# A change to a kernel

A Trainium2 kernel in raw Bass. Each change is traced through the code before it is run; then its result is given, and at the end why.

## The inputs

From the reference program:

~~~python
D_MODEL = 1024
BATCH = 1
SEQ = 256
DEPTH = 2
N_MIXERS = 2
N_A = (DEPTH + 1) // 2
N_B = DEPTH // 2
EPS = 1e-6
M_HEADS = 8
M_DV = D_MODEL // M_HEADS
M_DK = M_DV // 2
M_CHUNK = 128
GATE_CAP = 15.0
A_IN = 2 * M_HEADS * M_DK + 2 * D_MODEL + 2 * M_HEADS
G_CHUNK = 128
G_FFN = 4 * D_MODEL
G_HALF = G_FFN // 2
G_GROUP = 128
G_GROUPS = G_HALF // G_GROUP
FFN_HIDDEN = 4 * D_MODEL
DEPTH_2 = 1
CHUNK = 64
Q_BLOCK = 128
ATT_HEADS = 8
ATT_HEAD_DIM = 64
ATT_WIDTH = ATT_HEADS * ATT_HEAD_DIM
IDX_HEADS = 8
IDX_DIM = 64
TOPK_MAX = 256
REL_BUCKETS = 32
REL_MAX_DIST = 1024
CONV_CH = 512
CONV_WIDTH = 31
N_BRANCH = 2
PEER_HEADS = 8
N_KEYS = 128
N_EXPERTS = N_KEYS * N_KEYS
PEER_QDIM = 256
PEER_HALF = PEER_QDIM // 2
PEER_TOPK = 16
PEER_TOKEN_BLOCK = 128
PLE_DIM = 256
IN_WIDTHS = (ATT_WIDTH, ATT_WIDTH, ATT_WIDTH, IDX_HEADS * IDX_DIM, IDX_DIM, IDX_HEADS, 2 * CONV_CH, N_BRANCH * D_MODEL)
_drawn_inputs = setup_inputs
def setup_inputs(seed=0):
    out = dict(first_inputs(seed))
    for name, value in second_inputs(seed + 1).items():
        if name != "x":
            out[name + "_2"] = value
    return out
def setup_inputs(seed=0):
    import zlib
    import numpy as np
    out = dict(_drawn_inputs(seed))
    spreads = {}
    factors = {'b_b_in': 3.69,
     'b_ln_b': 4.771,
     'rel_bias_2': 3.916,
     'b_gate_2': 7.805,
     'q_norm_g_2': 6.201,
     'k_norm_g_2': 6.072,
     'conv_b_2': 3.092,
     'conv_ln_b_2': 4.4,
     'ple_norm_g_2': 7.224}
    for name, (base, spread) in spreads.items():
        noise = np.random.default_rng([zlib.crc32(name.encode()), seed]).standard_normal(out[name].shape)
        drawn = base * np.exp(spread * noise) if base else spread * noise
        out[name] = __import__('jax').numpy.asarray(drawn.astype(out[name].dtype))
    for name, factor in factors.items():
        out[name] = (out[name] * factor).astype(out[name].dtype)
    return out
~~~

## The kernel

This version passes the check below. Parts that the changes do not touch are left out, as marked.

~~~python
from contextlib import ExitStack
import concourse.bass as bass
from concourse import mybir
ALU = mybir.AluOpType
ACT = mybir.ActivationFunctionType
F32 = mybir.dt.float32
F32R = mybir.dt.float32r
U32 = mybir.dt.uint32
AX_X = mybir.AxisListType.X
P = 128
TOK = 256
TT = TOK // P
D = 1024
DC = D // P
H = 8
DK, DV = 64, 128
# ... lines 17 to 32 left out
RING = 4
HALF = 2048
GBUF = 16
HEADS = 2
SLICE = HEADS * PK
# ... lines 38 to 45 stand in the diff
         "out")
WIDE = ("a_v", "a_o", "a_out", "b_v", "qkv", "out")
LONG = {"down0": 4, "down1": 4, "b_out": 2}
FEWER = {"down0": 2, "down1": 2, "b_out": 2, "att": 2, "conv": 2}
BLOCKS = [(name, FEWER.get(name, n)) for name, n in UNITS]
ADA = {"ada0a": (0, 0), "ada0b": (0, 4), "ada0c": (0, 6), "ada0d": (0, 8), "ada0e": (0, 10), "ada1a": (1, 0),
       "ada1b": (1, 2), "ada1c": (1, 4), "ada1d": (1, 8), "ada1e": (1, 10), "ada1f": (1, 6)}
# ... lines 53 to 63 left out
    out["end"] = at
    return out
# ... lines 66 to 72 stand in the diff
        if name in AHEAD:
            later, count = AHEAD[name]
# ... lines 75 to 78 left out
ORDER = ring_order()
RAW = {slot: h for h, slot in enumerate(ORDER)}
PAIRED = [RAW[name, 2 * i] for name, n in UNITS if name in COLUMNS for i in range(n)]
FIRST = ("a_qk", "up0", "b_u", "up1", "qi")
RAW_OF = [RAW[name, i] for name, n in UNITS if name in SPLIT for i in range(2 * n)]
X_SPLIT = ["norm0", "norm1", "norm2", "norm3", "norm4"]
X_MIXED = ["mix_a", "mix_c"]
POSTS = ["a_out", "down0", "b_out", "down1"]
def signal(name, i):
    units = {"down0": 4, "down1": 4, "b_out": 2, "att": 0.5, "conv": 0.5}.get(name, 1)
    halves = int(2 * units * (i + 1))
    if name in SPLIT:
        return "split_used", SPLIT0[name] + halves
    h = RAW[name, halves - 1]
    return f"raw_free{h % RING}", h // RING + 1
# ... lines 94 to 108 left out
        nb, s = divmod(j, 2 * parts)
# ... lines 110 to 121 left out
def build(nc, A, out):
    with ExitStack() as ctx:
# ... lines 124 to 128 left out
        def sb(name, shape, dt=F32):
            return ctx.enter_context(nc.sbuf_tensor(name, shape, dt))
        ring = sb("ring", [P, RING, HALF])
        modf = sb("mod", [P, 10 * D])
        xs = sb("xs", [P, TT, D])
        with ExitStack() as whole:
            arena = whole.enter_context(nc.sbuf_tensor("arena", [P, 12808], F32))
            ybuf = whole.enter_context(nc.sbuf_tensor("ybuf", [P, TT, D], F32))
            hT = whole.enter_context(nc.sbuf_tensor("hT", [P, DC, TOK], F32))
# ... lines 138 to 145 left out
        cB = sb("cB", [P, DC, P])
        with ExitStack() as dense:
            whi, wlo = [dense.enter_context(nc.sbuf_tensor(name, [P, 2, HALF], F32R)) for name in ("whi", "wlo")]
# ... lines 149 to 206 left out
        vtok = carve(arena, 2048, (TT, H, DV))
# ... lines 208 to 291 left out
        G = ctx.enter_context(nc.psum_tensor("G", [P, 2, 2, 512], F32))
# ... lines 293 to 296 left out
        raw_full = [sem(f"raw_full{i}") for i in range(RING)]
        raw_free = [sem(f"raw_free{i}") for i in range(RING)]
        hi_done, split_used = sem("hi_done"), sem("split_used")
        g_free = [sem("g_free0"), sem("g_free1")]
# ... lines 301 to 304 left out
        def block_done(eng, name, i):
            what, count = signal(name, i)
            eng.wait_ge(sem(what), count)
            return BLOCK0[name] + i
        def read_out(eng, name, i):
            b = BLOCK0[name] + i
            eng.wait_ge(g_free[b % 2], b // 2 + 1)
# ... lines 312 to 314 left out
        def Gc(b):
            return G[:, b, :, :].rearrange("p a (c n) -> p (a c) n", n=TOK)
# ... lines 317 to 319 left out
        def _(sp):
            sp.dma_start(ccol, A["c"]).then_inc(sem("l_c"), 16)
            for h, (name, j) in enumerate(ORDER):
                if h - RING in PAIRED:
                    sp.wait_ge(raw_free[(h + 1) % RING], (h - 3) // RING + 1)
                    sp.sem_inc(raw_free[h % RING], 1)
                if name in COLUMNS and RAW[name, j - j % 2] % RING == RING - 1:
                    j = j + 1 - 2 * (j % 2)
                if h >= RING:
                    sp.wait_ge(raw_free[h % RING], h // RING)
                dst = ring[:, h % RING, :]
                if name in LONG or name in WIDE:
                    dst = dst.rearrange("p (h n) -> p h n", h=2)
                sp.dma_start(dst, slot_source(A["wpack"], name, j)).then_inc(raw_full[h % RING], 16)
# ... lines 334 to 341 left out
        @block.gpsimd
# ... lines 343 to 353 stand in the diff
                    r = 2 * DC * (2 * l + k)
# ... lines 355 to 362 left out
            read_out(pool, "ada0a", 1)
# ... lines 364 to 376 left out
            pool.wait_ge(sem("rel_out"), 16)
# ... lines 378 to 388 stand in the diff
            for k in range(2):
# ... lines 390 to 401 stand in the diff
            pool.wait_ge(sem("dots_done"), 3)
# ... lines 403 to 425 left out
        def _(act):
# ... lines 427 to 431 left out
            made = [0]
            def split_high(q, raw):
                act.wait_ge(raw_full[raw % RING], 16 * (raw // RING + 1))
                if q >= 2:
                    act.wait_ge(split_used, q - 1)
                nc.scalar.activation(whi[:, q % 2, :], ring[:, raw % RING, :], ACT.Copy).then_inc(hi_done, 1)
            def split_one(name, unit, half):
                q = made[0]
                assert q == SPLIT0[name] + 2 * unit + half
                split_high(q, RAW_OF[q])
                made[0] += 1
            def split(name, unit):
                for half in range(2):
                    split_one(name, unit, half)
            def x_high(name):
                for g in range(4):
                    n = TURN0[name] + g
                    act.wait_ge(t_free[n % 2], n // 2 + 1)
                    nc.scalar.activation(hTh[:, 2 * g:2 * g + 2, :], hT[:, 2 * g:2 * g + 2, :],
                                         ACT.Copy).then_inc(sem("x_high"), 1)
            def mixed_high(name):
                for g in range(4):
                    n = TURN0[name] + g
                    act.wait_ge(t_ready, n + 1)
                    nc.scalar.activation(hTh[:, 2 * g:2 * g + 2, :].rearrange("p c n -> p (c n)"), T[:, n % 2, :],
                                         ACT.Copy).then_inc(sem("mixed_high"), 1)
            def norm(n):
# ... lines 459 to 464 left out
                else:
                    for t in range(TT):
                        act.wait_ge(sem(("x_begun", "x_ready")[t]), n)
# ... lines 468 to 474 stand in the diff
                for t in range(TT):
# ... lines 476 to 480 left out
                for t in range(TT):
                    nc.scalar.activation(ybuf[:, t, :], xs[:, t, :], ACT.Copy,
                                         scale=rstd[:, t:t + 1]).then_inc(sem("norm_xhat"), 1)
                split_one(FIRST[n], 0, 0)
                x_high(f"norm{n}")
                split_one(FIRST[n], 0, 1)
            def post(name):
                p, parts = POSTS.index(name), LONG.get(name, 0)
                def y_square(nb, t, b):
                    if p + nb:
                        act.wait_ge(sem("y_square"), 4 * p + 2 * nb + t - 1)
                    nc.scalar.activation(junk[:, 512 * t:512 * t + 512], G[:, b % 2, t, :], ACT.Square,
                                         accum_out=ssy[:, nb, t:t + 1]).then_inc(sem("y_square"), 1)
# ... lines 494 to 499 stand in the diff
                            act.wait_ge(sem("y_row"), 3 * p + 2)
# ... lines 501 to 506 left out
            def ffn(f):
                for u in range(8):
                    split(*((f"up{f}", u + 1) if u < 7 else (f"down{f}", 0)))
                    b = block_done(act, f"up{f}", u)
                    if u >= 2:
                        act.wait_ge(sem("f_low"), 8 * f + u - 1)
                    nc.scalar.activation(fsq[:, u % 2, :, :], Gc(b % 2), ACT.Relu).then_inc(g_free[b % 2], 1)
                    act.wait_ge(sem("f_square"), 8 * f + u + 1)
                    nc.scalar.activation(fhT[:, 4 * u:4 * u + 4, :], fsq[:, u % 2, :, :],
                                         ACT.Copy).then_inc(sem("f_high"), 1)
# ... lines 517 to 519 left out
            norm(0)
            split("a_qk", 1)
# ... lines 522 to 526 left out
            for n, (dst, scale) in enumerate(((qT, 1.0), (kT, DK ** -0.5))):
                if n == 1:
                    split("a_v", 0)
# ... lines 530 to 549 stand in the diff
            for nb in range(2):
                b = block_done(act, "a_o", nb)
                nc.scalar.activation(osig[:, :, nb * 512:(nb + 1) * 512], G[:, b % 2, :, :],
                                     ACT.Sigmoid).then_inc(g_free[b % 2], 1)
# ... lines 554 to 556 left out
            split_one("a_out", 0, 0)
            mixed_high("mix_a")
            split_one("a_out", 0, 1)
            split("a_out", 1)
            post("a_out")
            norm(1)
            ffn(0)
            norm(2)
            act.wait_ge(sem("l_small"), 80)
            for u in range(4):
                split("b_u" if u < 3 else "b_v", (u + 1) % 4)
                b = block_done(act, "b_u", u)
                for c in range(4):
                    ins = nc.scalar.activation(uT[:, 4 * u + c, :], Gc(b % 2)[:, c, :], ACT.Gelu,
                                               bias=bucol[:, 4 * u + c:4 * u + c + 1])
                ins.then_inc(g_free[b % 2], 1)
# ... lines 573 to 585 stand in the diff
                    act.wait_ge(sem("gated"), 2 * r + t + 1)
                    nc.scalar.activation(uhT[part], uT[part], ACT.Copy).then_inc(sem("u_high"), 1)
            post("b_out")
            norm(3)
            ffn(1)
            norm(4)
            split("glu", 0)
            b = block_done(act, "qi", 0)
            nc.scalar.activation(qiT, Gc(b % 2), ACT.Copy).then_inc(g_free[b % 2], 1)
# ... lines 595 to 604 left out
            split("glu", 1)
            b = block_done(act, "glu", 0)
            nc.scalar.activation(aT, Gc(b % 2), ACT.Copy).then_inc(g_free[b % 2], 1)
            rectify(0)
            split("qkv", 0)
            b = block_done(act, "glu", 1)
            nc.scalar.activation(gsig, Gc(b % 2), ACT.Sigmoid).then_inc(g_free[b % 2], 1)
            rectify(1)
            for n, dst in enumerate((qtok, ktok, vatt)):
                if n < 2:
                    split("qkv", n + 1)
# ... lines 616 to 621 left out
                b = block_done(act, "qkv", n)
                nc.scalar.activation(dst, G[:, b % 2, :, :], ACT.Copy).then_inc(g_free[b % 2], 1)
                if n == 0:
                    rectify(2)
            def gate_sigmoid(nb):
                b = block_done(act, "gates", nb)
                nc.scalar.activation(gates[:, :, nb * 512:(nb + 1) * 512], G[:, b % 2, :, :],
                                     ACT.Sigmoid).then_inc(g_free[b % 2], 1)
# ... lines 630 to 651 left out
            def first_head():
                act.wait_ge(sem("head_made"), 1)
                nc.scalar.activation(pqT[:, 0:2, 0:P], M8[:, 4:6, :], ACT.Copy).then_inc(sem("head_query"), 1)
# ... lines 655 to 658 left out
            def queries(e):
                if e < 2:
                    act.wait_ge(sem("query_made"), e + 1)
                else:
                    h = 2 * UNIT0["peer_q"] + (1, 3, 4, 5, 6, 7)[e - 2]
                    act.wait_ge(raw_free[h % RING], h // RING + 1)
# ... lines 665 to 670 left out
                nc.scalar.activation(dst, src.rearrange("p (c n) -> p c n", n=P if e < 4 else TOK),
                                     ACT.Copy).then_inc(sem("query_read"), 1)
# ... lines 673 to 737 left out
        def _(pe):
            def raw(h):
                pe.wait_ge(raw_full[h % RING], 16 * (h // RING + 1))
                return ring[:, h % RING, :].rearrange("p (k n) -> p k n", k=DC)
            def block_free(b):
                if b >= 2:
                    pe.wait_ge(g_free[b % 2], b // 2)
# ... lines 745 to 748 left out
            def wide(b, q, k0, lhs_hi, lhs_lo, first, last):
                wh, wl = [buf[:, q % 2, :].rearrange("p (h k n) -> p h k n", h=2, k=4) for buf in (whi, wlo)]
                for t in range(TT):
                    dst = G[:, b % 2, t, :].rearrange("p (h n) -> p h n", h=2)
# ... lines 753 to 757 left out
            def rows(b, half, w, xT, first=True, last=True):
                for c in range(2):
                    ins = product(G[:, b % 2, half, c * TOK:(c + 1) * TOK], lambda k: w[:, k, c * P:(c + 1) * P],
                                  lambda k: xT[:, k, :], first, last)
# ... lines 762 to 769 stand in the diff
                        raw(h + half)
                    s = h % RING
                    w = (ring[:, s:s + 2, :] if s < RING - 1 else ring[:, 0:RING:RING - 1, :]).rearrange("p s (k c n) -> p s k c n", k=DC, c=2)
                    for k in range(DC):
                        for j in range(4):
                            r = slice(32 * j, 32 * j + 32)
                            dst = G[r, b % 2, 0, 0:P].rearrange("p (s c n) -> p s c n", s=2, c=2)
                            ins = nc.tensor.matmul(dst, cB[:, k, 0:32], w[:, :, k, :, r], start=(k == 0), stop=(k == DC - 1))
                    ins.then_inc(raw_free[(h + 1) % RING], 1)
            def split_half(b, half, q, ready=None):
                wh, wl = [buf[:, q % 2, :].rearrange("p (k n) -> p k n", k=DC) for buf in (whi, wlo)]
                for piece in range(2):
                    dst = G[:, b % 2, half, piece * TOK:(piece + 1) * TOK]
# ... lines 783 to 797 left out
            def simple(kind, xT, name, n=None, u0=0, ready=None):
                for i in range(u0, u0 + (n or dict(UNITS)[name])):
                    b = BLOCK0[name] + i
                    block_free(b)
                    for half in range(2):
                        h = RAW[name, 2 * i + half]
                        if name in SPLIT:
                            pe.wait_ge(raw_free[h % RING], h // RING + 1)
                            q = SPLIT0[name] + 2 * i + half
                            if kind is rows:
                                split_half(b, half, q, ready if half + i == 0 else None)
                            else:
                                if ready and i == 0:
                                    ready(2 * half)
                                    ready(2 * half + 1)
                                wide(b, q, 4 * half, lambda t, k: hTh[:, k, t * P:(t + 1) * P],
                                     lambda t, k: hTl[:, k, t * P:(t + 1) * P], half == 0, half == 1)
                        else:
                            kind(b, half, raw(h), xT).then_inc(raw_free[h % RING], 1)
# ... lines 817 to 820 left out
            def long_sum(name, nb, lhs_hi, lhs_lo, ready):
                b, slots = BLOCK0[name] + nb, 2 * LONG[name]
                block_free(b)
                for s in range(slots):
                    h, q = RAW[name, nb * slots + s], SPLIT0[name] + nb * slots + s
                    pe.wait_ge(raw_free[h % RING], h // RING + 1)
# ... lines 827 to 848 left out
            def norm(n):
# ... lines 850 to 854 left out
                for g in range(4):
                    turn(f"norm{n}", g, [scaled(t, c) for c in (2 * g, 2 * g + 1) for t in range(TT)])
# ... lines 857 to 860 left out
            pe.wait_ge(sem("cB"), 1)
            modulation_columns("ada0a")
# ... lines 863 to 867 left out
            norm(0)
            simple(rows, hT, "a_qk", 1, ready=x_split("norm0"))
            spare("gates")
            pe.wait_ge(sem("l_wgate"), 16)
            for t in range(TT):
                for k in range(DC):
                    ins = nc.tensor.matmul(M[:, 0, 16 * t:16 * t + 16], hT[:, k, t * P:(t + 1) * P], wgate[:, k, :],
                                           start=(k == 0), stop=(k == DC - 1))
            ins.then_inc(m_ready, 1)
            simple(rows, hT, "a_qk", 1, 1)
# ... lines 878 to 883 left out
            simple(wide, hT, "a_v", 1)
            for t in range(TT):
                spare("rb", t)
                pe.wait_ge(sem("diag"), t + 1)
                for g in range(2):
                    ins = nc.tensor.matmul(M[:, g, :], ones[:, :],
# ... lines 890 to 898 stand in the diff
            turn("k_tok", 0, [flipped(kT[:, c, 0:P]) for c in range(4)])
            for t in range(TT):
# ... lines 901 to 905 left out
                ins.then_inc(m_ready, 1)
# ... lines 907 to 913 stand in the diff
            spare("c_loc")
            for c in range(4):
                ins = nc.tensor.matmul(M[:, c // 2, (c % 2) * 256:(c % 2) * 256 + 256], kw[:, c * P:(c + 1) * P],
                                       vtok[:, 0, 2 * c:2 * c + 2, :].rearrange("p h e -> p (h e)"),
# ... lines 918 to 925 left out
            def pv(t):
                spare(f"pv{t}")
                for n in (TURN0["scoreT"] + 2 * t, TURN0["scoreT"] + 2 * t + 1):
                    pe.wait_ge(t_free[n % 2], n // 2 + 1)
# ... lines 930 to 938 stand in the diff
                                       start=True, stop=True)
            ins.then_inc(m_ready, 1)
            turned("n_loc", 1)
# ... lines 942 to 949 stand in the diff
            modulation_columns("ada1b")
            def ffn(f):
                simple(rows, hT, f"up{f}", 2, ready=x_split(f"norm{2 * f + 1}"))
                h0, q0, b0 = RAW[f"up{f}", 2] - 2, SPLIT0[f"up{f}"], BLOCK0[f"up{f}"]
                with pe.Fori(1, 4) as i:
                    for u in range(2):
                        pe.wait_ge(g_free[u], i + (b0 + u) // 2)
                        for half in range(2):
                            h = h0 + 2 * u + half
                            pe.wait_ge(raw_free[h % RING], i + (h // RING + 1))
# ... lines 960 to 963 left out
            norm(1)
            ffn(0)
            simple(modulation, cB, "ada1c", 1)
            norm(2)
            simple(modulation, cB, "ada1c", 1, 1)
            simple(rows, hT, "b_u", ready=x_split("norm2"))
# ... lines 970 to 977 left out
            def mixed_tokens(r):
                spare("sv", r)
                pe.wait_ge(sem("v_normed"), 2 * r + 1)
                for j in range(8):
                    g = 8 * r + j
                    ins = nc.tensor.matmul(M8[:, j, :], vsg[:, 0, g * P:(g + 1) * P], wsT[:, g, :], start=True, stop=True)
                ins.then_inc(m_ready, 1)
                pe.wait_ge(sem("v_normed"), 2 * r + 2)
                for half in range(2):
                    turn("svT", 2 * r + half, [(lambda dst, g=g: nc.tensor.matmul(dst, vsg[:, 1, g * P:(g + 1) * P], wsT[:, g, :],
                                                                                  start=True, stop=True))
                                               for g in range(8 * r + 4 * half, 8 * r + 4 * half + 4)])
            ws_sums(0)
            simple(wide, hT, "b_v", 2)
# ... lines 992 to 1001 stand in the diff
            modulation_columns("ada1f")
            norm(3)
            ffn(1)
            norm(4)
            simple(rows, hT, "qi", ready=x_split("norm4"))
            spare("kiwi")
            pe.wait_ge(sem("l_kiwi"), 16)
            for k in range(DC):
                nc.tensor.matmul(M[:, 0, 0:TOK], wkiwi[:, k, 0:2 * AH], hT[:, k, :], start=(k == 0), stop=(k == DC - 1))
            for t in range(TT):
                for k in range(DC):
                    ins = nc.tensor.matmul(M[:, 1, H * t:H * t + H], hT[:, k, t * P:(t + 1) * P],
                                           wkiwi[:, k, 2 * AH:], start=(k == 0), stop=(k == DC - 1))
            ins.then_inc(m_ready, 1)
            for i, (t, h0, nh) in enumerate(((0, 0, 8), (1, 0, 4), (1, 4, 4))):
                simple(*((rows, hT, "glu", 1, 0), (rows, hT, "glu", 1, 1), (wide, hT, "qkv", 1, 0))[i])
                if i == 0:
                    pe.wait_ge(m_free, SPARE0["kiwi"] + 1)
                    read_out(pe, "qi", 0)
# ... lines 1021 to 1028 left out
            simple(wide, hT, "qkv", 2, 1)
            pe.wait_ge(sem("l_bgate"), 16)
            def gate_product(nb):
                b = BLOCK0["gates"] + nb
                block_free(b)
                for half in range(2):
                    h, c0 = 2 * (UNIT0["gates"] + nb) + half, 512 * nb + 256 * half
                    w = raw(h)
                    for t in range(TT):
                        dst = G[:, b % 2, t, 256 * half:256 * (half + 1)]
                        nc.tensor.matmul(dst, ones[0:1, :], bgrow[0:1, c0:c0 + 256], start=True, stop=False)
                        ins = product(dst, lambda k: hT[:, k, t * P:(t + 1) * P], lambda k: w[:, k, :], False)
                    ins.then_inc(raw_free[h % RING], 1)
# ... lines 1042 to 1088 left out
            for name, xT in (("att", attT), ("conv", cT)):
# ... lines 1090 to 1094 left out
                for nb in range(2):
# ... lines 1096 to 1103 left out
                    ins.then_inc(raw_free[h % RING], 1)
# ... lines 1105 to 1132 left out
            def release(ins, slot):
                ins.then_inc(raw_free[(2 * UNIT0["peer_q"] + slot) % RING], 1)
# ... lines 1135 to 1222 left out
        def _(dve):
# ... lines 1224 to 1238 left out
            def block_read(ins, name, i):
                ins.then_inc(g_free[(BLOCK0[name] + i) % 2], 1)
# ... lines 1241 to 1244 left out
            made = [0]
            def split_low(q, raw):
                dve.wait_ge(hi_done, q + 1)
                V.tensor_tensor(wlo[:, q % 2, :], ring[:, raw % RING, :], whi[:, q % 2, :].bitcast(F32),
                                ALU.subtract).then_inc(raw_free[raw % RING], 1)
            def split_one(name, unit, half):
                q = made[0]
                assert q == SPLIT0[name] + 2 * unit + half
                split_low(q, RAW_OF[q])
                made[0] += 1
# ... lines 1255 to 1264 stand in the diff
                        V.tensor_tensor(hTl[:, c, :], hT[:, c, :], hTh[:, c, :].bitcast(F32),
                                        ALU.subtract).then_inc(sem("x_low"), 1)
            def turned_in(name):
                for g in range(4):
                    n = TURN0[name] + g
                    dve.wait_ge(sem("mixed_high"), 4 * X_MIXED.index(name) + g + 1)
                    V.tensor_tensor(hTl[:, 2 * g:2 * g + 2, :].rearrange("p c n -> p (c n)"), T[:, n % 2, :],
                                    hTh[:, 2 * g:2 * g + 2, :].rearrange("p c n -> p (c n)").bitcast(F32),
                                    ALU.subtract).then_inc(t_free[n % 2], 1)
            def modulations(name, units=(0, 1)):
                l, first = ADA[name]
                dve.wait_ge(sem(f"l_mod{l}"), 32)
                for i in units:
                    b = block_done(dve, name, i)
                    part = mod_part(l, first // 2)[:, i * 512:(i + 1) * 512]
                    block_read(V.tensor_tensor(part, part, G[:, b % 2, 0, :], ALU.add), name, i)
                for i in units:
                    read_out(dve, name, i)
            def pick_columns(name, i):
                l, first = ADA[name]
                b = block_done(dve, name, i)
                m, half = (first + i) // 2, (first + i) % 2
                block_read(V.tensor_tensor(picked, G[:, b % 2, 0, 0:P].rearrange("p (c n) -> p c n", c=4),
                                           bcast(eye32, 1, 4), ALU.mult), name, i)
                read_out(dve, name, i)
                link(V.tensor_reduce(mcol[:, l, m - m // 3, 4 * half:4 * half + 4], picked, AX_X, ALU.add))
            def bias_columns(name):
                l, first = ADA[name]
                m = first // 2 - first // 6
                part = slice(m, m + dict(UNITS)[name] // 2)
                link(V.tensor_tensor(mcol[:, l, part, :], mcol[:, l, part, :], bcol[:, l, part, :], ALU.add))
            def columns(name):
                for i in range(dict(UNITS)[name]):
                    pick_columns(name, i)
                bias_columns(name)
# ... lines 1300 to 1307 left out
            def norm(n, filler=None):
# ... lines 1309 to 1313 left out
                elif n < 5:
                    for t in range(TT):
# ... lines 1316 to 1323 left out
                        if filler and filler != "ada1c":
                            pick_columns(filler, t)
                        elif filler and t == 1:
# ... lines 1327 to 1333 stand in the diff
                        src = T[:, p, (c % 2) * TOK:(c % 2 + 1) * TOK]
                        if n < 4:
                            ins = V.tensor_scalar(hT[:, c, :], src, scol[:, n, c:c + 1],
                                                  mcol[:, n // 2, 2 * (n % 2), c:c + 1], ALU.mult, ALU.add)
                        else:
# ... lines 1339 to 1347 stand in the diff
                else:
                    for g in range(4):
                        evac(g)
                    reciprocal()
            def y_rows(p, nb):
                name, part = POSTS[p], slice(nb * 512, (nb + 1) * 512)
                b = block_done(dve, name, nb)
                row = mod_part(p // 2, 3 * (p % 2) + 2)[:, part]
                y = ybuf if p == 0 else y2
                for t in (nb, 1 - nb):
                    if (nb, t) != (1, 1):
                        dve.wait_ge(sem("y_square"), 4 * p + 2 * nb + t + 1)
                    ins = V.tensor_tensor(y[:, t, part], G[:, b % 2, t, :], row, ALU.mult)
# ... lines 1361 to 1363 left out
                        ins.then_inc(sem("y_row"), 1)
# ... lines 1365 to 1370 stand in the diff
                y = ybuf if p == 0 else y2
# ... lines 1372 to 1381 left out
            def squares(f):
                for u in range(8):
                    sq, part = fsq[:, u % 2, :, :], slice(4 * u, 4 * u + 4)
                    split(*((f"up{f}", u + 1) if u < 7 else (f"down{f}", 0)))
# ... lines 1386 to 1388 left out
                    V.tensor_tensor(flT[:, part, :], sq, fhT[:, part, :].bitcast(F32), ALU.subtract).then_inc(sem("f_low"), 1)
            def long_lows(name, j0, j1):
                for j in range(j0, j1):
                    split_one(name, j // 2, j % 2)
# ... lines 1393 to 1398 left out
            V.tensor_copy(cB[:, :, :], bcast(cact, 2, P)).then_inc(sem("cB"), 1)
            dve.wait_ge(sem("l_consts"), 16)
            link(V.tensor_reduce(eye32, ident.rearrange("p (g i) -> p i g", g=4), AX_X, ALU.add))
            for i in range(4):
                pick_columns("ada0a", i)
# ... lines 1404 to 1406 left out
            bias_columns("ada0a")
# ... lines 1408 to 1411 left out
            norm(0)
            split("a_qk", 1)
# ... lines 1414 to 1421 left out
            split_one("a_v", 0, 0)
            spare_done("cum")
            spare_read(V.tensor_copy(gcum, M[:, 0, 0:32].rearrange("p (t a n) -> p t a n", t=TT, a=2)), "cum")
            link(V.tensor_tensor(gr, gii, gcum[:, :, 0, :], ALU.subtract))
# ... lines 1426 to 1440 stand in the diff
            link(V.tensor_scalar(nmx, mx, -1.0, None, ALU.mult))
            link(V.tensor_tensor(dif, mprev, mx, ALU.subtract))
# ... lines 1443 to 1453 stand in the diff
            for t in range(TT):
# ... lines 1455 to 1461 left out
            for t in range(TT):
# ... lines 1463 to 1465 left out
                spare_read(V.tensor_tensor(d, MP, d, ALU.mult), "score", t)
# ... lines 1467 to 1473 stand in the diff
            spare_read(V.tensor_copy(cbd[DK:P, :, DV:], m4[DK:P, :, DV:]), "c_loc")
            p = turn_done("n_loc", 0)
            t4 = T[:, p, :].rearrange("p (c n) -> p c n", c=4)
# ... lines 1477 to 1487 stand in the diff
            p = turn_done("qn", 0)
            V.tensor_copy(qnv.rearrange("p (c n) -> p c n", c=4),
                          T[:, p, :].rearrange("p (c n) -> p c n", c=4)[:, :, 0:2]).then_inc(t_free[p], 1)
# ... lines 1491 to 1498 stand in the diff
            link(V.scalar_tensor_tensor(out=dabs, in0=den, scalar=-1.0, in1=den, op0=ALU.mult, op1=ALU.max))
# ... lines 1500 to 1502 left out
            for t in range(TT):
                link(V.tensor_tensor(decT[:, t, :, :], dec[:, t, :, :], dec[:, t, :, :], ALU.mult))
# ... lines 1505 to 1511 stand in the diff
                link(V.tensor_tensor(hfac[:, t, :], hfac[:, t, :], dinv[:, t, :], ALU.mult))
# ... lines 1513 to 1519 stand in the diff
            split("a_out", 1)
# ... lines 1521 to 1525 left out
            norm(1, "ada1b")
            squares(0)
            long_lows("down0", 2, 10)
            y_rows(1, 0)
            long_lows("down0", 10, 16)
            scale_column(1, 0)
            post(1)
            norm(2, "ada1c")
            dve.wait_ge(sem("l_ws"), 16)
            V.tensor_tensor(wsT, wsT, bcast(upper, 1, GG), ALU.mult).then_inc(sem("ws_masked"), 1)
            for u in (1, 2, 3):
                split("b_u", u)
            split("b_v", 0)
# ... lines 1539 to 1549 left out
                for t in range(TT):
                    V.bn_stats(bst[:, t, nb, :], vsg[:, t, nb * 512:(nb + 1) * 512]).then_inc(sem("v_stats"), 1)
# ... lines 1552 to 1557 stand in the diff
                if nb:
                    statistics(nb - 1)
# ... lines 1560 to 1565 left out
            pick_columns("ada1d", 0)
            dve.wait_ge(sem("ln_std"), 1)
            link(V.reciprocal(lnr, lnstd))
            for r in range(2):
                for t in range(TT):
                    v = vsg[:, t, r * D:(r + 1) * D]
                    V.tensor_scalar(v, v, mv[:, t, 0:1], lnr[:, t:t + 1], ALU.subtract, ALU.mult).then_inc(sem("v_normed"), 1)
# ... lines 1573 to 1579 stand in the diff
                for j in range(8):
                    g = 8 * r + j
# ... lines 1582 to 1602 left out
            def gated_low(t, r):
                c = slice(8 * r, 8 * r + 8)
# ... lines 1605 to 1621 stand in the diff
            long_lows("b_out", 6, 8)
            gain_row(1, 1)
            post(2)
            norm(3, "ada1f")
            squares(1)
            long_lows("down1", 2, 10)
            y_rows(3, 0)
            long_lows("down1", 10, 16)
            post(3)
            norm(4)
            split("glu", 0)
# ... lines 1633 to 1652 left out
            for i, (t, h0, nh) in enumerate(((0, 0, 8), (1, 0, 4), (1, 4, 4))):
                split(*(("glu", 1), ("qkv", 0), ("qkv", 1))[i])
# ... lines 1655 to 1819 left out
            def first_heads():
# ... lines 1821 to 1834 left out
                V.tensor_tensor(topv[:, 0:HEADS, :], topv[:, 0:HEADS, :], bcast(gmax[:, 0:HEADS], 2, PK),
                                ALU.subtract).then_inc(sem("topv"), 1)
            def choose(q, part):
# ... lines 1838 to 1845 left out
                else:
# ... lines 1847 to 1854 left out
                    V.tensor_tensor(topv[:, h, :], topv[:, h, :], bcast(gmax[:, h], 2, PK),
                                    ALU.subtract).then_inc(sem("topv"), 1)
# ... lines 1857 to 1902 left out
            def embed_add(t):
                dve.wait_ge(sem("proj_done"), t + 1)
                for nb in range(2):
                    n = slice(nb * 512, (nb + 1) * 512)
                    dve.wait_ge(sem("ple_sig"), 2 * t + nb + 1)
                    V.tensor_tensor(sig[:, t, n], G[:, 0, nb, :], sig[:, t, n], ALU.mult).then_inc(sem("proj_read"), 1)
# ... lines 1909 to 1999 left out
~~~

## The check

Each version is built for the chip and then run in the instruction-level simulator with its race detector on. The run must end, and the outputs must be finite and agree with the reference within bounds. A version can fail by a data race, a semaphore race, a deadlock, NaN or inf, wrong values, a read of memory that it has not written, or a refusal by the build. The simulator fills memory that was never written with NaN and refuses most reads of bytes that still belong to an earlier tile.

## Change 1, to the kernel above

~~~diff
--- before.py
+++ after.py
@@ -38,8 +38,8 @@
 SLICES = H // HEADS
 STEPS = TT * SLICES
 DIAGS = 8
-UNITS = [("ada0a", 4), ("a_qk", 2), ("a_v", 2), ("ada0c", 2), ("a_o", 2), ("ada0b", 2), ("ada0d", 2),
-         ("ada1a", 2), ("ada0e", 2), ("a_out", 2), ("ada1b", 2), ("up0", 8), ("down0", 8), ("ada1c", 2), ("b_u", 4),
+UNITS = [("ada0a", 4), ("a_qk", 2), ("a_v", 2), ("a_o", 2), ("ada0b", 2), ("ada0c", 2), ("ada0d", 2),
+         ("ada0e", 2), ("ada1a", 2), ("a_out", 2), ("ada1b", 2), ("up0", 8), ("down0", 8), ("ada1c", 2), ("b_u", 4),
          ("b_v", 4), ("ada1d", 2), ("ada1e", 2), ("b_out", 4), ("ada1f", 2), ("up1", 8), ("down1", 8), ("qi", 1),
          ("glu", 2), ("qkv", 3), ("gates", 4), ("att", 1), ("conv", 1), ("out", 2), ("peer_q", 4), ("ple", 2)]
 SPLIT = ("a_qk", "a_v", "a_o", "a_out", "up0", "down0", "b_u", "b_v", "b_out", "up1", "down1", "qi", "qkv", "glu",
@@ -66,7 +66,7 @@
 UNIT0, BLOCK0, TURN0, SPARE0 = starts(UNITS), starts(BLOCKS), starts(TURNS), starts(SPARES)
 SPLIT0 = starts([(name, 2 * n * (name in SPLIT)) for name, n in UNITS])
 COLUMNS = ("ada0a", "ada0c", "ada0d", "ada1a", "ada1b", "ada1d", "ada1f")
-AHEAD = {'ada0c': ('a_o', 2)}
+AHEAD = {'ada1b': ('up0', 1), 'ada1c': ('b_u', 1), 'ada1d': ('b_out', 1), 'ada1f': ('up1', 1)}
 def ring_order():
     order, taken = [], {}
     for name, n in UNITS:
@@ -343,11 +343,6 @@
         def _(pool):
             def load(dst, src, name):
                 pool.dma_start(dst, src).then_inc(sem(name), 16)
-            def low(name):
-                q, raw = SPLIT0[name], RAW[name, 0]
-                pool.wait_ge(hi_done, q + 1)
-                nc.gpsimd.tensor_tensor(wlo[:, q % 2, :], ring[:, raw % RING, :], whi[:, q % 2, :].bitcast(F32),
-                                        ALU.subtract).then_inc(raw_free[raw % RING], 1)
             load(consts[:, :], A["consts"], "l_consts")
             for l in range(2):
                 for k in range(2):
@@ -378,11 +373,9 @@
             pool.wait_ge(m_free, SPARE0["pv1"] + 1)
             for k in range(2):
                 load(gain0[:, k, :], A["norm_g"][0, 2 * k + 1].partition_broadcast(P), "l_gain")
-            low("up0")
             pool.wait_ge(sem("x_ready"), 2)
             load(wsT, A["wsT"], "l_ws")
             load(bsrow.rearrange("p a b -> p (a b)"), A["bs"].partition_broadcast(P), "l_sgu")
-            low("b_u")
             for n in (TURN0["norm2"] + 2, TURN0["norm2"] + 3):
                 pool.wait_ge(t_free[n % 2], n // 2 + 1)
             load(bvrow, A["bv"].partition_broadcast(P), "l_bv")
@@ -390,12 +383,10 @@
                 if k == 1:
                     pool.wait_ge(sem("gains"), 3)
                 load(gain1, A["norm_g"][1, 2 * k + 1].partition_broadcast(P), "l_gain")
-            low("up1")
             pool.wait_ge(sem("x_ready"), 4)
             load(wkiwi, A["wkiwi"], "l_kiwi")
             load(relH, bass.AP(rel_dram.tensor, 0, [[1, P], [RELS, H], [1, TOK]]), "l_relh")
             load(clng, A["conv_ln_g"].partition_broadcast(P), "l_cln")
-            low("qi")
             for n in (TURN0["norm4"] + 2, TURN0["norm4"] + 3):
                 pool.wait_ge(t_free[n % 2], n // 2 + 1)
             load(bgrow[0:1, :], A["b_gate"].unsqueeze(0), "l_bgate")
@@ -468,7 +459,6 @@
                         link(nc.scalar.activation(ybuf[:, t, :], xs[:, t, :], ACT.Square, accum_out=ss[:, t:t + 1]))
                         nc.scalar.activation(std[:, t:t + 1], ss[:, t:t + 1], ACT.Sqrt, bias=epsc,
                                              scale=1.0 / D).then_inc(sem(("norm_std0", "norm_std")[t]), 1)
-                    split_one(FIRST[n], 0, 0)
                     x_high(f"norm{n}")
                     split_one(FIRST[n], 0, 1)
                     return
@@ -494,6 +484,8 @@
                 for nb in range(2):
                     for j in range(2 * parts * nb + 2, min(2 * parts * (nb + 1) + 2, 4 * parts)):
                         split_one(name, j // 2, j % 2)
+                    if nb == 1:
+                        split_one(FIRST[p + 1], 0, 0)
                     b = block_done(act, name, nb)
                     for t in range(TT):
                         if (nb, t) == (1, 1):
@@ -530,20 +522,15 @@
                 b = block_done(act, "a_qk", n)
                 nc.scalar.activation(dst, Gc(b % 2), ACT.Copy, scale=scale).then_inc(g_free[b % 2], 1)
             split("a_v", 1)
-            for nb in range(2):
-                if nb == 1:
-                    split_one("a_o", 0, 0)
-                b = block_done(act, "a_v", nb)
-                nc.scalar.activation(vtok[:, :, 4 * nb:4 * nb + 4, :].rearrange("p t h e -> p t (h e)"),
-                                     G[:, b % 2, :, :], ACT.Copy).then_inc(g_free[b % 2], 1)
-            split_one("a_o", 0, 1)
             act.wait_ge(sem("mx"), 1)
             link(nc.scalar.activation(einter, dif, ACT.Exp))
             link(nc.scalar.activation(enm, mj, ACT.Exp, scale=-1.0))
             nc.scalar.activation(wgt, wdif, ACT.Exp, scale=-1.0).then_inc(sem("wgt"), 1)
             for nb in range(2):
-                if nb == 1:
-                    split("a_o", 1)
+                b = block_done(act, "a_v", nb)
+                nc.scalar.activation(vtok[:, :, 4 * nb:4 * nb + 4, :].rearrange("p t h e -> p t (h e)"),
+                                     G[:, b % 2, :, :], ACT.Copy).then_inc(g_free[b % 2], 1)
+                split("a_o", nb)
                 for h in range(H):
                     nc.scalar.activation(dec[:, nb, h, :], dec[:, nb, h, :], ACT.Exp,
                                          bias=nmx[:, nb, h:h + 1]).then_inc(sem("decay"), 1)
@@ -573,13 +560,14 @@
             for nb in range(4):
                 if nb < 3:
                     split("b_v", nb + 1)
+                else:
+                    split_one("b_out", 0, 0)
                 read_out(act, "b_v", nb)
                 v = vsg[:, :, nb * 512:(nb + 1) * 512]
                 nc.scalar.activation(v, v, ACT.Gelu).then_inc(sem("v_gelu"), 1)
             act.wait_ge(sem("ln_var"), 1)
             nc.scalar.activation(lnstd, mv[:, :, 1], ACT.Sqrt, bias=epsc).then_inc(sem("ln_std"), 1)
-            for n in range(2):
-                split_one("b_out", 0, n)
+            split_one("b_out", 0, 1)
             for r in range(2):
                 for t in range(TT):
                     part = (slice(None), slice(8 * r, 8 * r + 8), slice(t * P, (t + 1) * P))
@@ -762,8 +750,8 @@
                 return ins
             def modulation(b, half, w, xT):
                 return product(G[:, b % 2, 0, half * 256:(half + 1) * 256], lambda k: xT[:, k, :], lambda k: w[:, k, :])
-            def modulation_columns(name, units=(0, 1, 2, 3)):
-                for i in units[0:dict(UNITS)[name]]:
+            def modulation_columns(name):
+                for i in range(dict(UNITS)[name]):
                     b, h = BLOCK0[name] + i, RAW[name, 2 * i]
                     block_free(b)
                     for half in range(2):
@@ -890,9 +878,7 @@
                                            diag[:, t, 4 * g:4 * g + 4, :].rearrange("p h n -> p (h n)"),
                                            start=True, stop=True)
                 ins.then_inc(m_ready, 1)
-                if t == 0:
-                    simple(wide, hT, "a_v", 1, 1)
-            modulation_columns("ada0c")
+            simple(wide, hT, "a_v", 1, 1)
             simple(wide, hT, "a_o")
             for i in range(2):
                 read_out(pe, "a_qk", i)
@@ -907,7 +893,8 @@
                 if t == 0:
                     simple(modulation, cB, "ada0b")
                 else:
-                    modulation_columns("ada0d", (0,))
+                    modulation_columns("ada0c")
+                    modulation_columns("ada0d")
             for i in range(2):
                 read_out(pe, "a_v", i)
             turned("k_tok", 1)
@@ -930,9 +917,8 @@
                 for h in range(H):
                     ins = nc.tensor.matmul(M8[:, h, :], decT[:, t, h, :], vtok[:, t, h, :], start=True, stop=True)
                 ins.then_inc(m_ready, 1)
-            modulation_columns("ada0d", (1,))
+            simple(modulation, cB, "ada0e")
             pv(0)
-            modulation_columns("ada1a", (0,))
             spare("qc")
             for c in range(4):
                 ins = nc.tensor.matmul(M[:, c // 2, (c % 2) * 256:(c % 2) * 256 + 256], qT[:, c, P:2 * P], cbd[:, c, :],
@@ -942,8 +928,7 @@
             turn("qn", 0, [(lambda dst, c=c: nc.tensor.matmul(dst[:, 0:2], qT[:, c, P:2 * P], nbd[:, c, :],
                                                               start=True, stop=True)) for c in range(4)])
             pv(1)
-            modulation_columns("ada1a", (1,))
-            simple(modulation, cB, "ada0e")
+            modulation_columns("ada1a")
             pe.wait_ge(sem("mixed_a"), 2)
             turn_stream("mix_a", ybuf)
             simple(wide, hT, "a_out", ready=mixed_split("mix_a"))
@@ -992,10 +977,10 @@
             ws_sums(1)
             simple(wide, hT, "b_v", 2, 2)
             modulation_columns("ada1d")
+            mixed_tokens(0)
             simple(modulation, cB, "ada1e", 1)
-            mixed_tokens(0)
+            mixed_tokens(1)
             simple(modulation, cB, "ada1e", 1, 1)
-            mixed_tokens(1)
             for nb in range(2):
                 long_sum("b_out", nb, lambda t, k: uhT[:, k, t * P:(t + 1) * P], lambda t, k: ulT[t][:, k, :],
                          lambda s: pe.wait_ge(sem("u_low"), 2 * (s // 2) + 2))
@@ -1255,10 +1240,12 @@
             def split(name, unit):
                 for half in range(2):
                     split_one(name, unit, half)
-            def x_parts(name, evac):
+            def x_parts(name, evac, n):
                 for g in range(5):
                     if g < 4:
                         evac(g)
+                    if (n, g) == (0, 2):
+                        split_one(FIRST[n], 0, 0)
                     if g > 0:
                         c = slice(2 * g - 2, 2 * g)
                         dve.wait_ge(sem("x_high"), 4 * X_SPLIT.index(name) + g)
@@ -1327,7 +1314,6 @@
                             modulations(filler, (0,))
                     if filler and filler != "ada1c":
                         bias_columns(filler)
-                    made[0] += 1
                 def evac(g):
                     p = turn_done(f"norm{n}", g)
                     for c in (2 * g, 2 * g + 1):
@@ -1339,9 +1325,7 @@
                             ins = V.tensor_scalar(hT[:, c, :], src, ncols[:, n, c:c + 1], None, ALU.mult)
                     ins.then_inc(t_free[p], 1)
                 if n < 5:
-                    x_parts(f"norm{n}", evac)
-                    if n == 0:
-                        split_one(FIRST[n], 0, 0)
+                    x_parts(f"norm{n}", evac, n)
                     split_one(FIRST[n], 0, 1)
                     if filler == "ada1c":
                         modulations(filler, (1,))
@@ -1365,6 +1349,7 @@
                 if nb == 0:
                     V.tensor_scalar(ybias, ssy[:, 0, :], 1.0 / D, EPS, ALU.mult, ALU.add).then_inc(sem("y_bias"), 1)
             def post(p):
+                split_one(FIRST[p + 1], 0, 0)
                 y_rows(p, 1)
                 dve.wait_ge(sem("y_row"), 3 * p + 3)
                 read_out(dve, POSTS[p], 0)
@@ -1426,15 +1411,14 @@
             for t in range(TT):
                 V.tensor_tensor(diag[:, t, :, :], bcast(ident, 1, H), bcast(gr[:, t, :], 2, P), ALU.mult).then_inc(sem("diag"), 1)
             split_one("a_v", 0, 1)
-            split_one("a_v", 1, 0)
             for t in range(TT):
                 spare_done("rb", t)
                 link(V.tensor_reduce(maxr[:, t, :], M8, AX_X, ALU.max))
                 spare_read(V.tensor_tensor(dec[:, t, :, :], M8, bcast(causal, 1, H), ALU.add), "rb", t)
                 if t == 0:
-                    split_one("a_v", 1, 1)
-                    split_one("a_o", 0, 0)
+                    split_one("a_v", 1, 0)
                 link(V.tensor_reduce(rowm[:, t, :], dec[:, t, :, :], AX_X, ALU.max))
+            split_one("a_v", 1, 1)
             link(V.scalar_tensor_tensor(out=mprev[:, 1, :], in0=maxr[:, 0, :], scalar=0.0, in1=gcum[:, 0, 1, :],
                                         op0=ALU.max, op1=ALU.add))
             link(V.tensor_tensor(mx, mprev, rowm, ALU.max))
@@ -1443,11 +1427,8 @@
             link(V.tensor_tensor(mj, gcum[:, :, 0, :], mx, ALU.add))
             V.scalar_tensor_tensor(out=wdif, in0=maxr[:, 0, :], scalar=0.0, in1=gr[:, 0, :],
                                    op0=ALU.max, op1=ALU.subtract).then_inc(sem("mx"), 1)
-            pick_columns("ada0c", 0)
-            split_one("a_o", 0, 1)
-            pick_columns("ada0c", 1)
-            bias_columns("ada0c")
-            split("a_o", 1)
+            for i in range(2):
+                split("a_o", i)
             for i in range(2):
                 read_out(dve, "a_o", i)
             dve.wait_ge(sem("l_hnorm"), 16)
@@ -1467,7 +1448,9 @@
                 link(V.tensor_reduce(rsum[:, t, :], dec[:, t, :, :], AX_X, ALU.add))
                 if t == 0:
                     modulations("ada0b")
-            pick_columns("ada0d", 0)
+                else:
+                    columns("ada0c")
+                    columns("ada0d")
             spare_done("c_loc")
             m4 = M[:, :, :].rearrange("p b (c n) -> p (b c) n", n=2 * DV)
             link(V.tensor_copy(cbd[0:DK, :, 0:DV], m4[0:DK, :, 0:DV]))
@@ -1477,11 +1460,9 @@
             link(V.tensor_copy(nbd[0:DK, :, 0:1], t4[0:DK, :, 0:1]))
             V.tensor_copy(nbd[DK:P, :, 1:2], t4[DK:P, :, 0:1]).then_inc(t_free[p], 1)
             copies("scoreT", [decT[:, t, 4 * g:4 * g + 4, :].rearrange("p h n -> p (h n)") for t in range(TT) for g in range(2)])
-            pick_columns("ada0d", 1)
-            bias_columns("ada0d")
+            modulations("ada0e")
             spare_done("pv0")
             spare_read(V.tensor_copy(dec[:, 0, :, :], M8), "pv0")
-            pick_columns("ada1a", 0)
             dve.wait_ge(sem("rel_out"), 16)
             spare_done("qc")
             spare_read(V.tensor_tensor(qc, M8, bcast(einter[:, 1, :], 2, DV), ALU.mult), "qc")
@@ -1491,8 +1472,6 @@
             dve.wait_ge(t_free[p], (TURN0["qn"] // 2) + 1)
             spare_done("pv1")
             spare_read(V.tensor_tensor(dec[:, 1, :, :], M8, qc, ALU.add), "pv1")
-            pick_columns("ada1a", 1)
-            bias_columns("ada1a")
             link(V.tensor_copy(den[:, 0, :], rsum[:, 0, :]))
             link(V.tensor_tensor(den[:, 1, :], qnv, einter[:, 1, :], ALU.mult))
             link(V.tensor_tensor(den[:, 1, :], den[:, 1, :], rsum[:, 1, :], ALU.add))
@@ -1505,7 +1484,6 @@
                 link(V.tensor_reduce(ssn[:, t, :], decT[:, t, :, :], AX_X, ALU.add))
                 V.scalar_tensor_tensor(out=ssd[:, t, :], in0=ssn[:, t, :], scalar=1.0 / DV, in1=dabs[:, t, :],
                                        op0=ALU.mult, op1=ALU.mult).then_inc(sem("ssd"), 1)
-            modulations("ada0e", (0,))
             for t in range(TT):
                 dve.wait_ge(sem("hroot"), t + 1)
                 link(V.reciprocal(hfac[:, t, :], hroot[:, t, :]))
@@ -1513,7 +1491,7 @@
                 link(V.tensor_tensor(dec[:, t, :, :], dec[:, t, :, :], bcast(hfac[:, t, :], 2, DV), ALU.mult))
                 V.tensor_tensor(ybuf[:, t, :], dec[:, t, :, :].rearrange("p h n -> p (h n)"), osig[:, t, :],
                                 ALU.mult).then_inc(sem("mixed_a"), 1)
-            modulations("ada0e", (1,))
+            columns("ada1a")
             split_one("a_out", 0, 0)
             turned_in("mix_a")
             split_one("a_out", 0, 1)
@@ -1552,6 +1530,8 @@
             for nb in range(4):
                 if nb < 3:
                     split("b_v", nb + 1)
+                else:
+                    split_one("b_out", 0, 0)
                 b = block_done(dve, "b_v", nb)
                 block_read(V.tensor_tensor(vsg[:, :, nb * 512:(nb + 1) * 512], G[:, b % 2, :, :],
                                            bcast(bvrow[:, nb * 512:(nb + 1) * 512], 1, TT), ALU.add), "b_v", nb)
@@ -1573,7 +1553,6 @@
                 if r == 0:
                     pick_columns("ada1d", 1)
                     bias_columns("ada1d")
-            modulations("ada1e", (0,))
             for i in range(4):
                 read_out(dve, "b_u", i)
             def gate(t, r):
@@ -1605,17 +1584,17 @@
                 part = (slice(None), c, slice(t * P, (t + 1) * P))
                 dve.wait_ge(sem("u_high"), 2 * r + t + 1)
                 V.tensor_tensor(ulT[t][:, c, :], uT[part], uhT[part].bitcast(F32), ALU.subtract).then_inc(sem("u_low"), 1)
-            split_one("b_out", 0, 0)
             for r in range(2):
                 for t in range(TT):
                     gate(t, r)
                 for t in range(TT):
                     gated_low(t, r)
+                modulations("ada1e", (r,))
                 if r == 0:
                     split_one("b_out", 0, 1)
-                    modulations("ada1e", (1,))
+            long_lows("b_out", 2, 3)
             gain_row(1, 0)
-            long_lows("b_out", 2, 4)
+            long_lows("b_out", 3, 4)
             scale_column(1, 1)
             long_lows("b_out", 4, 6)
             y_rows(2, 0)
~~~

### Trace

1. Hunks in order.
- `UNITS`: `a_o` and `ada0b` move before `ada0c`, and `ada0e` before `ada1a`. Ring and block indices move.
- `AHEAD`: one slot of `up0`, `b_u`, `b_out`, `up1` goes before `ada1b`, `ada1c`, `ada1d`, `ada1f`. The `a_o` entry goes.
- Pool: `low` and its four calls go (`wlo`, `raw_free`).
- ACT: the first split moves from `norm` to `post`; `a_v` copies move behind the `mx` exponentials; `b_out` splits move.
- PE: `modulation_columns` loses `units`; the `ada0c/0d/0e/1a` and `ada1e` products move, and `a_v` unit 1 follows both `rb` products.
- DVE: `x_parts` splits at norm 0, g 2; `made[0] += 1` goes; `post` splits; modulation reads and `b_out` lows move.

2. Does each remaining `low` run exactly once? Pool made the first low of `FIRST[1..4]`, with `made[0] += 1` skipping it on DVE. Both are gone, and DVE `post(p)` now has `split_one(FIRST[p + 1], 0, 0)` for p = 0..3. Norm 0 has it at g 2. The following `split_one(FIRST[n], 0, 1)` gets the next q, so the assertion holds. On ACT, norm 0 keeps its printed split before `x_high`; the returning branch for later n loses it and `post` gains it at nb 1. Both counters agree.

3. Ring positions, halves. `ada0a` 0..7, `a_qk` 8..11, `a_v` 12..15, `a_o` 16..19, `ada0b` 20..23, `ada0c` 24..27, `ada0d` 28..31, `ada0e` 32..35, `ada1a` 36..39, `a_out` 40..43, `up0` half 0 at 44, `ada1b` 45..48, `up0` half 1 at 49. The body of `ring_order` is partly left out; the old `('a_o', 2)` matches counting halves, since unit 0 was split before `ada0c`.

4. The `ada1b` pairs now start at odd slots. Is 47/48 legal? 47 % 4 = 3, so `j = j + 1 - 2 * (j % 2)` loads j 3 in slot 3 and j 2 in slot 0. PE takes `ring[:, 0:RING:RING-1, :]`, slots 0 and 3, hence j 2 then 3. For 45/46, s = 1 and `ring[:, 1:3]` is in order. The step of 3 * 2048 = 6144 elements fits the 16-bit field of the Trainium skill's SBUF page, and partitions still come from dim 0.

5. Semaphores of those pairs: PE increments only the second slot. At h = 49, SP waits `raw_free[2]` >= 46 // 4 + 1 = 12, increments `raw_free[1]`, then waits it >= 12. At h = 51 it waits `raw_free[0]` >= 13 and increments `raw_free[3]`. The next increment of slot 1 is DVE's low of 49, which needs the load issued after SP's increment. No two increments compete for one count.

6. Can half 44 stall its ring? h = 48 needs slot 44 free. DVE frees it in `post(0)` before `y_rows(0, 1)`. ACT's high half needs `split_used` through the third half of `a_out`; PE can reach that, because `a_out` block 1 needs only the block two earlier. ACT has finished nb 0 and reaches the split before its `y_row` wait. PE then makes `ada1b` after DVE frees G in `y_rows(0, 0)` and `post(0)`. For `down0` the ACT ranges are j 2..9 and 10..15, then `b_u`; DVE makes 2..9, 10..15, then `post(1)`. `b_out` to `up1`, and `down1` to adjacent `qi`, have the same shape.

7. PE `ffn` uses `h0 = RAW[up, 2] - 2`. For `up0`, halves from 1 on are contiguous: RAW 2 is 50, h0 48; i = 1, u = 0 gives 48 + 4 = 52, half 4; i = 3, u = 1, half = 1 gives 63, half 15. The first two units use `RAW` directly. Block counts are all even before `up0`, so `g_free[u]` keeps its bank.

8. Mixer start. PE makes `a_v` 0, `rb` 0, `rb` 1, `a_v` 1. Does ACT waiting on `mx` before freeing `a_v` block it? `mx` needs both `rb` results and DVE's lows of `a_v` 1. ACT made those highs in `split("a_v", 1)`, whose waits need only `a_v` 0 used. PE `a_v` 1 uses the other bank from `a_v` 0. ACT then copies `a_v` 0, splits `a_o` 0 and runs the decays; `a_o` 0 finds G free. `a_o` 1 highs need `a_o` 0 used, which DVE lows permit. The circle does not close.

9. Does the later `vtok` write meet its reader? PE waits `read_out(pe, "a_v", i)` for both units before `c_loc`; ACT increments `g_free` on those copies. The decay bias `nmx` precedes `mx` on DVE. `hTh` and `hTl` must survive until `a_o` in both orders, so moving `a_v` 1 exposes no shorter lifetime.

10. Modulations: PE makes score 0, `ada0b`, score 1, `ada0c`, `ada0d`, the transposes, `ada0e`, `pv` 0, `qc`, `qn`, `pv` 1, `ada1a`. DVE reads `ada0b` at t 0, columns `ada0c`, `ada0d` at t 1, then copies `scoreT`, reads `ada0e`, then `pv0`. Every block_free finds a reader not behind that PE product. `columns("ada1a")` comes after `mixed_a`; PE made unit 0 and 1 on two free banks, and its `mixed_a` wait follows. `a_out` at 40 needs 36 freed, which PE does without ACT. `ada0e` is complete before norm 1.

11. `b_v` and `b_out`. ACT nb 3 splits `b_out` (0,0), needing `b_v` (3,0) used; PE has its lows from DVE nb 2 and its bank from DVE nb 1. ACT then waits for `b_out` (0,1), whose load needs the first slot of `ada1e`. PE reaches `ada1e` 0 after `ada1d` and `mixed_tokens(0)`. `mixed_tokens(0)` needs `v_normed`, made after ACT's `ln_std`, which precedes ACT's wait. `svT` turns 0 and 1 need only older turns. So ACT resumes and gives `u_high`.

12. For r 0 DVE gates, lows, reads `ada1e` 0, splits (0,1). PE then makes `mixed_tokens(1)`, freed by the r 0 gates, and `ada1e` 1, read after r 1. Lows 2, 3, 4..5, 6..7 follow once each, and both `ada1e` parts precede `gain_row(1, 1)`.

13. Pool's removed `hi_done` waits: before `wsT` stands `x_ready` 2, after `up0` and `down0`. Before `bvrow` stand the `norm2` t_free waits; before `wkiwi`, `x_ready` 4; before `bgrow`, the `norm4` waits. Only `bsrow` and the gain loads lie between, and these keep printed waits. Some Pool loads (lines 355 to 376) and the arena layout are left out; no guess is made at them.

14. Weighing: ring, block and split orders agree on SP, ACT, PE and DVE. The riskiest new access is the wrapped pair 47/48, closed by the swap of `j` and the 0:RING:RING-1 view. The riskiest wait is ACT on `b_out` (0,1), closed by PE reaching `ada1e` 0 before anything that needs `u_high`. No fault was met, so a pass is forecast, with the hidden aliases as remaining doubt.

Verdict before the run: it passes the check (chance of passing: 87 in 100).

### Result

The version passed the check. It also gave the right result on a Trainium2 chip.

## Why change 1 passed

A near version deadlocked:

~~~text
DeadlockException: Deadlock detected!
simulate(): machine quiescent with 49 timeline(s) still parked — deadlock:
  core 0 I-10813: parked on SemWait { wait: SyncWait { sync_type: semaphore, id: 105, ant_name: Some("raw_free1"), wait_mode: sem_ge_imm, wait_value: Some(27), wait_reg: None }, receive_overhead_ns: 7 }
  core 0 I-285: parked on SemWait { wait: SyncWait { sync_type: semaphore, id: 105, ant_name: Some("raw_free1"), wait_mode: sem_ge_imm, wait_value: Some(26), wait_reg: None }, receive_overhead_ns: 0 }
[cut]
~~~

From that version to this one:

~~~diff
--- before.py
+++ after.py
@@ -67,5 +67,5 @@
 SPLIT0 = starts([(name, 2 * n * (name in SPLIT)) for name, n in UNITS])
 COLUMNS = ("ada0a", "ada0c", "ada0d", "ada1a", "ada1b", "ada1d", "ada1f")
-AHEAD = {'ada1b': ('up0', 1), 'ada1c': ('b_u', 1), 'ada1d': ('b_out', 2), 'ada1f': ('up1', 1)}
+AHEAD = {'ada1b': ('up0', 1), 'ada1c': ('b_u', 1), 'ada1d': ('b_out', 1), 'ada1f': ('up1', 1)}
 def ring_order():
     order, taken = [], {}
@@ -978,8 +978,8 @@
             simple(wide, hT, "b_v", 2, 2)
             modulation_columns("ada1d")
+            mixed_tokens(0)
             simple(modulation, cB, "ada1e", 1)
-            mixed_tokens(0)
+            mixed_tokens(1)
             simple(modulation, cB, "ada1e", 1, 1)
-            mixed_tokens(1)
             for nb in range(2):
                 long_sum("b_out", nb, lambda t, k: uhT[:, k, t * P:(t + 1) * P], lambda t, k: ulT[t][:, k, :],
@@ -1554,5 +1554,4 @@
                     pick_columns("ada1d", 1)
                     bias_columns("ada1d")
-            modulations("ada1e", (0,))
             for i in range(4):
                 read_out(dve, "b_u", i)
@@ -1586,5 +1585,4 @@
                 dve.wait_ge(sem("u_high"), 2 * r + t + 1)
                 V.tensor_tensor(ulT[t][:, c, :], uT[part], uhT[part].bitcast(F32), ALU.subtract).then_inc(sem("u_low"), 1)
-            split_one("b_out", 0, 1)
             for r in range(2):
                 for t in range(TT):
@@ -1592,8 +1590,10 @@
                 for t in range(TT):
                     gated_low(t, r)
+                modulations("ada1e", (r,))
                 if r == 0:
-                    modulations("ada1e", (1,))
+                    split_one("b_out", 0, 1)
+            long_lows("b_out", 2, 3)
             gain_row(1, 0)
-            long_lows("b_out", 2, 4)
+            long_lows("b_out", 3, 4)
             scale_column(1, 1)
             long_lows("b_out", 4, 6)
~~~

The risk is a ring load that waits for a `b_out` low part standing behind the product that needs the load. In this version `AHEAD` puts only one `b_out` half before `ada1d`. `b_out` half 0 is slot 100, `ada1d` is 101 to 104, `ada1e` is 105 to 108, and `b_out` half 1 is 109. Load 104 needs slot 100 freed. DVE does that in the new `else: split_one("b_out", 0, 0)` at nb 3, before either `pick_columns("ada1d", …)`.

The near version had `'ada1d': ('b_out', 2)`: halves 0 and 1 were slots 100 and 101, and `ada1d` was 102 to 105. Load 105 waits for `raw_free1` to reach 105 // 4 = 26, which needs the low of 101. DVE made that low in `split_one("b_out", 0, 1)`, standing after `pick_columns("ada1d", 1)`. That read waits for `raw_free1` to reach 105 // 4 + 1 = 27. Both values are in the message, so I-285 is likely SP's wait and I-10813 likely DVE's. The message names neither engine; the cycle follows from the code.

Now half 1 needs only slot 105, which PE frees in `ada1e` unit 0, and DVE splits it after `modulations("ada1e", (r,))` for r = 0.

The trace in hindsight. The forecast was right. Step 11 came nearest: it tied `b_out` (0,1), slot 109, to the first `ada1e` slot, 105. It did not state the other half, that load 104 needs the low of slot 100 before `pick_columns("ada1d", 1)`, an edge of the kind the near version broke with load 105 and the low of 101; step 6 did this check for `up0` and carried it over to `b_u` and `up1`, but not to `b_out`.

Step 10 is false in "which PE does without ACT": `ada1a` stands after `pv(1)`, whose `decT` comes from `dec`, which ACT exponentiates. ACT's decays stand before its `a_out` splits, so no cycle follows.

Step 13 is false in "Only `bsrow` and the gain loads lie between": `relH` and `clng` do too, behind `x_ready` 4.

Step 3 is false in "since unit 0 was split before `ada0c`": the old DVE code made the low of `a_o` (0,1) between `pick_columns("ada0c", 0)` and `pick_columns("ada0c", 1)`. The ring positions do not depend on it.

Steps 3 and 13 rest on left-out lines; the pass settles them for this run.

To carry over. When a ring slot is loaded ahead of another unit's slots, number the slots and check that the engine freeing the early slot does so before it waits for the product whose load reuses that slot.
